# A change to a kernel

A Trainium2 kernel in raw Bass. Each change is traced through the code before it is run; then its result is given, and at the end why.

## The inputs

From the reference program:

~~~python
D_MODEL = 1024
BATCH = 1
SEQ = 1024
DEPTH = 1
DEC_BATCH = 8
DEC_SEQ = 8
PAST_LEN = 8192
PAGE_SIZE = 128
N_META = 16
H_R = 8
HD_R = 64
C_R = H_R * HD_R
D_W_LORA = 64
D_A_LORA = 64
D_G_LORA = 128
P_R = 3 * C_R + D_W_LORA + D_A_LORA + D_G_LORA
LNX_EPS = 64e-5
H_A = 8
H_KV = 4
HD_A = 64
C_A = H_A * HD_A
C_KV = H_KV * HD_A
H_IDX = 8
D_IDX = 64
TOPK_MAX = 256
P_A = C_A + 2 * C_KV + H_IDX * D_IDX + H_IDX + D_IDX
ROPE_THETA = 500000.0
ROT_FRAC = 4
Q_BLOCK = 128
P_G = 2 * D_MODEL
N_IN = P_R + P_A + P_G
D_FF = ((8 * D_MODEL // 3 + 127) // 128) * 128
CONV_W = 3
RMS_EPS = 1e-6
kernel_name = 'hybrid_rwkv7_dsa_step'
~~~

The reference program's inputs, by name, type and shape:

~~~text
x_prompt: float32 [1, 1024, 1024]
x_sample: float32 [8, 8, 1024]
cache_k: float32 [1, 640, 128, 4, 64]
cache_v: float32 [1, 640, 128, 4, 64]
cache_kidx: float32 [1, 640, 128, 64]
state_rwkv: float32 [1, 8, 8, 64, 64]
state_rwkv_shift: float32 [1, 8, 1792]
state_ffn_conv: float32 [1, 8, 2, 2816]
page_table: int32 [8, 64]
meta_tokens: float32 [16, 1024]
norm1_g: float32 [1, 1024]
w_in: float32 [1, 1024, 5448]
rwkv_mu: float32 [1, 1792]
rwkv_w0: float32 [1, 512]
rwkv_w_w2: float32 [1, 64, 512]
rwkv_a0: float32 [1, 512]
rwkv_w_a2: float32 [1, 64, 512]
rwkv_w_g2: float32 [1, 128, 512]
rwkv_k_k: float32 [1, 512]
rwkv_k_a: float32 [1, 512]
rwkv_r_k: float32 [1, 8, 64]
rwkv_lnx_g: float32 [1, 512]
rwkv_lnx_b: float32 [1, 512]
w_br_rwkv: float32 [1, 512, 1024]
w_br_attn: float32 [1, 512, 1024]
w_out: float32 [1, 1024, 1024]
norm2_g: float32 [1, 1024]
w_up: float32 [1, 1024, 5632]
conv_w: float32 [1, 3, 2816]
conv_b: float32 [1, 2816]
w_down: float32 [1, 2816, 1024]
final_norm_g: float32 [1024]
~~~

## The kernel

This version passes the check below. Parts that the changes do not touch are left out, as marked.

~~~python
import concourse.bass as bass
from concourse import mybir
from contextlib import ExitStack
F32 = mybir.dt.float32
I32 = mybir.dt.int32
U32 = mybir.dt.uint32
ALU = mybir.AluOpType
ACT = mybir.ActivationFunctionType
AX = mybir.AxisListType
D = 1024
KD = D // 128
N_META, SEQ = 16, 1024
TP = N_META + SEQ
NSEQ, QS = 8, 8
# ... lines 15 to 19 left out
HD = 64
# ... lines 21 to 230 left out
CH = 64
COLS = [(0, 368), (368, 368), (736, 368)]
def prompt_and_project(nc, I, S, E, T, xT, KX, kx_in, ya_out, ya_dram, PM_dram, shift_out, gates, ident):
# ... lines 234 to 236 left out
    NS = len(SEL)
# ... lines 238 to 241 left out
    with ExitStack() as sc:
        sc.enter_context(nc.cleanup_on_exit())
        def sb(name, shape, dt=F32):
            return sc.enter_context(nc.sbuf_tensor(f"dp_{name}", shape, dt))
# ... lines 246 to 249 left out
        bits, trial, step = (sb(n, [128, NS], I32) for n in ("bits", "trial", "step"))
        count, over, room = (sb(n, [128, NS]) for n in ("count", "over", "room"))
        P = sb("P", [128, 4, TP])
# ... lines 253 to 258 left out
        PACK, part, same = sb("PACK", [128, PW16]), sb("part", [128, 1]), sb("same", [128, 128])
# ... lines 260 to 279 left out
        NQ = len(QB)
        HEADS = [(0, None)] + [(j, h) for j in range(1, NQ) for h in range(8)]
# ... lines 282 to 299 left out
        bank = lambda f: PS[:, (4, 6)[f % 2]] if f < AHEAD else PS[:, 7]
# ... lines 301 to 307 left out
        with nc.Block() as block:
# ... lines 309 to 364 left out
            def _(pe):
# ... lines 366 to 402 left out
                def scores(x):
# ... lines 404 to 406 left out
                    if x == 0:
                        pe.wait_ge(padded, 1)
# ... lines 409 to 461 left out
                for d, (j, p) in enumerate(all_pieces):
                    if d == 4:
                        pe.wait_ge(padded, 1)
# ... lines 465 to 594 left out
            def _(pool):
# ... lines 596 to 610 left out
                for h in range(8):
                    pool.dma_start(P[16 * h:16 * h + 16, 3, :], SCORE[0:16, 0:TP]).then_inc(spread, 16)
# ... lines 613 to 617 left out
            def _(dve):
# ... lines 619 to 701 left out
                def pad():
                    dve.memset(QZ[:, :, :], 0.0)
                    dve.drain()
                    for y in range(2):
                        for g in range(2):
                            half, e = slice(HD * y, HD * y + HD), slice(2 * g, 2 * g + 2)
# ... lines 708 to 712 left out
                    for y in range(2):
                        half = slice(HD * y, HD * y + HD)
# ... lines 715 to 719 left out
                    dve.drain().then_inc(padded, 1)
# ... lines 721 to 775 left out
def sample_scores(nc, I, E, low, KX, SCT, kx_in, ya_out, sent, PM_dram, SC, ident):
    NR = 4 * 4
    with ExitStack() as sc:
        sc.enter_context(nc.cleanup_on_exit())
        def sb(name, shape, dt=F32):
            return sc.enter_context(nc.sbuf_tensor(f"ss_{name}", shape, dt))
# ... lines 782 to 796 left out
        with nc.Block() as block:
            @block.sync
            def _(sp):
# ... lines 800 to 809 left out
                for p in range(4):
                    sp.wait_ge(placed, 4 * p + 4)
                    for t in range(4):
                        rows = SCT[32 * t:32 * t + 16, p % 2].rearrange("p r n -> p (r n)")
                        early, late = SC[16 * p:16 * p + 16, :], SC[64 + 16 * p:64 + 16 * p + 16, :]
                        if t < 2:
                            sp.dma_start(early[:, 2048 * t:2048 * t + 2048], rows).then_inc(sent[p % 2], 16)
                        elif t == 2:
                            sp.dma_start(early[:, 4096:HALF], rows[:, 0:HALF - 4096]).then_inc(sent[p % 2], 16)
                            sp.dma_start(late[:, 0:6144 - HALF], rows[:, HALF - 4096:]).then_inc(sent[p % 2], 16)
                        else:
                            sp.dma_start(late[:, 6144 - HALF:PAST - HALF], rows).then_inc(sent[p % 2], 16)
# ... lines 822 to 828 left out
            def _(act):
                def weave(p):
                    for s in range(2):
# ... lines 832 to 834 left out
                        act.activation(KXI[:, p % 2, :, s, :], KX[s].rearrange("p (o d) -> p o d", d=HD),
                                       ACT.Copy).then_inc(woven, 1)
# ... lines 837 to 852 left out
            def _(pe):
                def own_keys():
                    for p in range(4):
                        for s in range(2):
                            rows = slice(64 * s, 64 * s + 64)
# ... lines 858 to 876 left out
                def dots(r, y):
# ... lines 878 to 882 left out
                    for x in range(2):
                        l = 32 * (2 * y + x) + 8 * (r % 4)
                        for s in range(2):
                            rows, out = slice(64 * s, 64 * s + 64), 64 * (s ^ x)
# ... lines 887 to 942 left out
def rwkv_factors(nc, I, PM_dram, PM, low, F, PL, pats, pats_in, sc_sent):
    PML, wa2, vec = low["PML"], low["wa2"], low["vec"]
    PARTS = [(0, 384), (384, 384), (768, 336)]
# ... lines 946 to 949 left out
    with ExitStack() as sc:
        sc.enter_context(nc.cleanup_on_exit())
        def sb(name, shape, dt=F32):
            return sc.enter_context(nc.sbuf_tensor(f"rf_{name}", shape, dt))
# ... lines 954 to 961 left out
        W0, W1, A0, A1, G0, G1, PC = (
            sc.enter_context(nc.psum_tensor(f"rf_P{i}", [128, 512], F32)) for i in range(7))
# ... lines 964 to 971 left out
        at = lambda u: (u // 4, u % 4, slice(PARTS[u // 4][0], sum(PARTS[u // 4])), PARTS[u // 4][1])
        with nc.Block() as block:
            @block.sync
            def _(sp):
                rows = PM_dram.rearrange("t p n -> p t n")
                sp.dma_start(PM[:, 4:8], rows[:, 4:8]).then_inc(k_in, 16)
                sp.dma_start(keep[:, :], I["keep"]).then_inc(keep_in, 16)
                sp.dma_start(hsum[:, :, :], I["hsum32"]).then_inc(hsum_in, 16)
                sp.dma_start(PM[:, 0:4], rows[:, 0:4]).then_inc(r_in, 16)
                for dst, src in ((hback[:, :, :], I["hback32"]), (g2[:, :], I["w_g2"]), (ones[:, :], I["ones_pair"])):
                    sp.dma_start(dst, src).then_inc(small_in, 16)
                sp.dma_start(PM[:, 8:12], rows[:, 8:12]).then_inc(v_in, 16)
# ... lines 984 to 1033 left out
            def _(act):
# ... lines 1035 to 1057 left out
                for u in range(NV):
# ... lines 1059 to 1066 left out
                    act.activation(F["G"][:, c, cols], PG[u % 2][:, 0:w], ACT.Copy).then_inc(g_read, 1)
# ... lines 1068 to 1132 left out
def rwkv_chunks(nc, I, PM, F, PL, pats, pats_in, M, soon, s_out, ss_out, yr_dram, ya_dram, SC_dram, gates, ident):
    with ExitStack() as sc:
        sc.enter_context(nc.cleanup_on_exit())
        def sb(name, shape, dt=F32):
            return sc.enter_context(nc.sbuf_tensor(f"rc_{name}", shape, dt))
# ... lines 1138 to 1140 left out
        RM, RN = (sb(n, [128, 3, 4, 128]) for n in ("RM", "RN"))
        MV, BK = (sb(n, [128, 4, 4, 128]) for n in ("MV", "BK"))
        Z2 = sb("Z2", [128, 3, 4, CH])
        ZT2, Q2 = (sb(n, [128, 2, 4, CH]) for n in ("ZT2", "Q2"))
        W1, WT, U = (sb(n, [128, 4, CH]) for n in ("W1", "WT", "U"))
        US = sb("US", [128, 4, CH])
        ST = sb("ST", [128, 4, CH])
        SS = sb("SS", [128, 4, NSEQ, CH])
        big, big2 = (sb(n, [128, NSEQ, CH]) for n in ("big", "big2"))
# ... lines 1150 to 1164 stand in the diff
        z_ready, q_done, q_read, z_done = (
# ... lines 1166 to 1176 stand in the diff
        parts = lambda b: [slice(0, 4)] if b == LASTB else [slice(0, 2), slice(2, 4)]
        kept = lambda c: 3 if c == SAMPLE else c % 3
        in_parts = lambda P, n, w: P[:, 0:n * w].rearrange("p (n w) -> p n w", n=n)
        levels = lambda c: 2 if c == SAMPLE else 5
        before = lambda c: sum(levels(x) for x in range(c % 2, c, 2))
        readied = lambda c: before(c) + len(range(c % 2, c, 2))
        row0 = lambda c: TP if c == SAMPLE else CH * (c - 1)
        width = lambda c: 16 if c == SHORT else CH
        def rows(c, g, i, p):
            if c == SHORT:
                return XP[g, i, p, :]
            src = (PM[g, p], PM[g, 12 + p], F["B"][g, p], PM[g, 4 + p], PM[g, 8 + p])[i]
            return src[:, row0(c):row0(c) + CH]
# ... lines 1190 to 1193 left out
        RH, AL, BE, KK, VV = range(5)
        with nc.Block() as block:
            @block.sync
            def _(sp):
                sp.dma_start(SS[:, :, :, :], I["state"]).then_inc(ss_in, 16)
                sp.wait_ge(ss_new, 4)
                sp.dma_start(ss_out, SS[:, :, :, :]).then_inc(soon["sent"], 16)
                for b in range(LASTB):
                    c, w = YC[b]
                    if b == 3:
                        sp.wait_ge(gram, 4 * SHORT)
                        sp.wait_ge(padded, 1)
# ... lines 1206 to 1216 left out
                        sp.wait_ge(y_done, SHORT)
                        sp.dma_start(M["SC"], SC_dram).then_inc(soon["sc_in"], 16)
                    sp.wait_ge(yr_ready, b + 1)
                    sp.dma_start(yr_dram[:, :, c:c + w], F["G"][:, :, c:c + w]).then_inc(
                        yr_out if b < 2 else soon["sent"], 16)
                sp.wait_ge(s_read, 17)
                sp.dma_start(s_out, ST[:, :, :]).then_inc(soon["sent"], 16)
                c, w = YC[LASTB]
                sp.wait_ge(yr_ready, LASTB + 1)
                sp.dma_start(yr_dram[:, :, c:c + w], F["G"][:, :, c:c + w]).then_inc(soon["sent"], 16)
            @block.gpsimd
            def _(pool):
                pool.memset(ST[:, :], 0.0)
                pool.drain().then_inc(started, 1)
                pool.memset(XP[:, :], 0.0)
                pool.drain()
                r, w = row0(SHORT), width(SHORT)
                for i, src in enumerate((PM[:, 0:4], PM[:, 12:16], F["B"], PM[:, 4:8], PM[:, 8:12])):
                    pool.tensor_copy(XP[:, i, :, 0:w], src[:, :, r:r + w])
# ... lines 1236 to 1258 stand in the diff
                def gram_b(n):
# ... lines 1260 to 1279 stand in the diff
                    if l == 0:
                        pe.wait_ge(g_dve, 3 * n + 2)
                    z = lambda g, p: Z2[g, n % 3, p, :]
                    corners(s, 0, lambda g, p: MV[g, kept(n), p, 0:CH], z, False)
                    corners(s, 2 * CH, z, eye, False).then_inc(q_done[s], 1)
                def level_z(n, l):
                    s = n % 2
                    k = before(n) + l
                    pe.wait_ge(q_read[s], k + 1)
                    corners(s, 0, lambda g, p: ZT2[g, s, p, :], lambda g, p: Q2[g, s, p, :], True).then_inc(z_done[s], 1)
                def chain_w(c):
# ... lines 1291 to 1328 stand in the diff
                        pe.wait_ge(ss_read, c)
                    if c > 4:
                        b, stage = divmod(c - 5, 4)
                        if stage == 0:
                            pe.wait_ge(centred, 2 * b + 2)
                        if stage == 1:
# ... lines 1335 to 1376 stand in the diff
                    for n, p in enumerate(range(4)[parts(b)[h]]):
                        last = pe.matmul(P[:, w * n:w * n + w], pairs[:, :], YR[:, p, c:c + w], start=True, stop=True)
                    last.then_inc(mean_done, 1)
                def variance(b, P):
                    w = YC[b][1]
                    pe.wait_ge(squared, min(2 * b + 2, 9))
                    for p in range(4):
                        last = pe.matmul(P[0:8, 0:w], hsum[:, p, :], SQ[:, p, 0:w], start=p == 0, stop=p == 3)
                    last.then_inc(var_done, 1)
                def back(b, h, P):
                    w = YC[b][1]
                    pe.wait_ge(rooted, b + 1)
                    for n, p in enumerate(range(4)[parts(b)[h]]):
                        last = pe.matmul(P[:, w * n:w * n + w], hback[:, p, :], var[:, b % 2, 0:w], start=True, stop=True)
                    last.then_inc(back_done, 1)
                pe.wait_ge(pats_in, 16 * 6)
                pe.wait_ge(started, 1)
                for c in range(-2, NCK):
                    x, n = c + 1, c + 2
                    chain = c >= 0
                    ahead = 0 <= x < NCK and levels(x) > 2
                    new = n < NCK
                    if chain:
# ... lines 1400 to 1458 stand in the diff
                    c, w = YC[b]
                    ps = parts(b)[h]
                    act.wait_ge(centred, 2 * b + h + 1)
                    if b:
                        act.wait_ge(var_done, b)
                    act.activation(SQ[:, ps, 0:w], YR[:, ps, c:c + w], ACT.Square).then_inc(squared, 1)
                def root(b):
                    w = YC[b][1]
                    act.wait_ge(var_read, b + 1)
                    act.activation(var[:, b % 2, 0:w], var[:, b % 2, 0:w], ACT.Sqrt).then_inc(deviated, 1)
                for c in range(-2, NCK):
                    x, n = c + 1, c + 2
                    ahead = 0 <= x < NCK and levels(x) > 2
# ... lines 1472 to 1499 stand in the diff
                root(LASTB)
# ... lines 1501 to 1522 stand in the diff
                    mask = masks[:, MQ + l:MQ + l + 1, :].rearrange("p (a b) n -> p a b n", a=1).to_broadcast([128, 2, 2, CH])
                    dve.tensor_tensor(in_banks(Q2[:, s]), square_of(s), mask, ALU.mult)
                    dve.tensor_copy(in_banks(ZT2[:, s]), turned_of(s))
                    dve.drain().then_inc(q_read[s], 1)
                def level_z(n, l):
                    s = n % 2
                    dve.wait_ge(z_done[s], before(n) + l + 1)
                    z = in_banks(Z2[:, n % 3])
# ... lines 1531 to 1537 stand in the diff
                    dve.drain().then_inc(s_read, 1)
                def spread_sample(p):
                    if p == 0:
                        dve.wait_ge(u_read, SAMPLE + 1)
                        dve.wait_ge(ss_in, 16)
                    for dst, src in ((big, US[:, p:p + 1, :]), (big2, MV[:, kept(SAMPLE), p:p + 1, CH:128])):
                        dve.tensor_tensor(dst[:, :, :], src.to_broadcast([128, NSEQ, CH]), own, ALU.mult)
# ... lines 1545 to 1551 stand in the diff
                    dve.drain().then_inc(ss_new, 1)
                def centre(b, h, P):
                    c, w = YC[b]
                    ps = parts(b)[h]
                    dve.wait_ge(mean_done, 2 * b + h + 1)
                    y = YR[:, ps, c:c + w]
                    dve.scalar_tensor_tensor(y, in_parts(P, ps.stop - ps.start, w), -1.0 / CH, y, ALU.mult, ALU.add)
                    dve.drain().then_inc(centred, 1)
                def variance(b, P):
                    w = YC[b][1]
                    dve.wait_ge(var_done, b + 1)
                    dve.tensor_scalar(var[:, b % 2, 0:w], P[0:8, 0:w], 1.0 / CH, 64e-5, ALU.mult, ALU.add)
                    dve.drain().then_inc(var_read, 1)
# ... lines 1565 to 1569 left out
                def gate(b, h, P):
                    c, w = YC[b]
                    ps = parts(b)[h]
                    n = ps.stop - ps.start
                    dve.wait_ge(back_done, 2 * b + h + 1)
                    z = in_parts((big, big2)[h][:, :, :].rearrange("p b n -> p (b n)"), n, w)
                    dve.tensor_tensor(z, YR[:, ps, c:c + w], in_parts(P, n, w), ALU.mult)
                    dve.drain().then_inc(gated, 1)
                    for i, p in enumerate(range(4)[ps]):
                        dve.scalar_tensor_tensor(z[:, i], z[:, i], lng[:, p:p + 1], F["RKK"][:, p, c:c + w],
                                                 ALU.mult, ALU.add)
                    dve.drain()
                    dve.tensor_tensor(F["G"][:, ps, c:c + w], z, F["G"][:, ps, c:c + w], ALU.mult)
                    if ps.stop == 4:
                        dve.drain().then_inc(yr_ready, 1)
                dve.wait_ge(pats_in, 16 * 6)
                dve.wait_ge(started, 1)
                for c in range(-2, NCK):
                    x, n = c + 1, c + 2
                    chain = c >= 0
                    ahead = 0 <= x < NCK and levels(x) > 2
                    new = n < NCK
                    if ahead:
# ... lines 1593 to 1646 stand in the diff
CUTS = ((0, 0), (0, 7), (1, 4))
W3 = 368
def merge_tiles(base, arena):
    return {
        "HT": base[:, 0:NF * W3].rearrange("p (f n) -> p f n", f=NF),
        "X1": base[:, 8096:11040].rearrange("p (k n) -> p k n", k=KD),
        "XN": base[:, 11040:13984].rearrange("p (k n) -> p k n", k=KD),
        "TQ": base[:, 13984:14368].rearrange("p (a i b q) -> p a i b q", a=2, i=3, b=NSEQ),
        "C": base[:, 14368:15104].rearrange("p (a n) -> p a n", a=2),
# ... lines 1656 to 1658 left out
        "G": arena[:, 7360:8832].rearrange("p (i n) -> p i n", i=4),
# ... lines 1660 to 1668 left out
def tail(nc, I, S, M, soon, gates, yr_dram, ya_dram, v_out, conv_out, y, ident):
# ... lines 1670 to 1672 left out
    with ExitStack() as sc:
        sc.enter_context(nc.cleanup_on_exit())
        def sb(name, shape, dt=F32):
            return sc.enter_context(nc.sbuf_tensor(f"tl_{name}", shape, dt))
        KV, SC, VAL, IDX, YT, G, WM, XR = (M[n] for n in ("KV", "SC", "VAL", "IDX", "YT", "G", "WM", "XR"))
# ... lines 1678 to 1680 left out
        HT, X1, XN, TQ, C, BC, SQ = (M[n] for n in ("HT", "X1", "XN", "TQ", "C", "BC", "SQ"))
# ... lines 1682 to 1686 left out
        TOTAL = sb("TOTAL", [128, W])
        RS = sb("RS", [128, W])
        AL = sb("AL", [128, NF, 2])
# ... lines 1690 to 1707 left out
        P = sb("P", [128, 2, NK])
# ... lines 1709 to 1712 left out
        R0, R1, R2, PSUM_S, K0, K1, PSS, PY = (
            sc.enter_context(nc.psum_tensor(f"tl_P{i}", [128, 512], F32)) for i in range(8))
# ... lines 1715 to 1742 left out
        use = {k: n for n, k in enumerate(order)}
        bank = lambda *k: RB[use[k] % 3]
        col = lambda g: slice(W * g, W * g + W)
        BY_PE, LAST = 2, 6
        sq_before = lambda n: KD * min(n, BY_PE) + (KD - LAST + 1) * max(n - BY_PE, 0)
        row_blocks = [(128 * i, min(128, W - 128 * i)) for i in range(3)]
        with nc.Block() as block:
            @block.sync
            def _(sp):
# ... lines 1752 to 1762 left out
                def load_gate(u):
# ... lines 1764 to 1767 left out
                    sp.dma_start(G[:, u % 4, :], gates[KD * (i % 2) + i // 2][:, col(g)]).then_inc(g_in[u % 4], 16)
# ... lines 1769 to 1835 left out
            def _(pe):
# ... lines 1837 to 1887 left out
                def rows(g):
                    pe.wait_ge(xn_done, 16 * g + 16)
                    for i in range(6):
                        r, n = row_blocks[i // 2]
                        out = take("rows", g, i)
                        for e in range(4):
                            last = pe.transpose(out[0:n, 128 * e:128 * e + 128], XN[:, 4 * (i % 2) + e, r:r + n],
                                                ident[:, :])
                        last.then_inc(turned, 1)
# ... lines 1897 to 1923 left out
                def slot(s):
# ... lines 1925 to 1960 left out
                    if s >= 4 and s % 2 == 0:
                        h = (s - 4) // 2
                        pe.wait_ge(untiled, h + 1)
                        if h:
                            pe.wait_ge(y_done, h)
# ... lines 1966 to 2028 left out
            def _(act):
                def square(i):
# ... lines 2031 to 2038 left out
                    to = TOTAL[:, :] if n >= BY_PE and t == 0 else SQ[:, t % 2, :]
                    act.activation(to, X1[:, t, :], ACT.Square).then_inc(squared, 1)
# ... lines 2041 to 2046 left out
                def rows(g):
                    for i in range(6):
                        r, n = row_blocks[i // 2]
                        act.wait_ge(turned, 6 * g + i + 1)
                        k = 3 * g + i // 2
                        if k:
                            act.wait_ge(y_out[i % 2], 16 * k)
                        act.activation(YROW[0:n, i % 2, :], bank("rows", g, i)[0:n, :], ACT.Copy)
                        act.drain().then_inc(row_read, 1)
                        act.drain().then_inc(freed[use["rows", g, i] % 3], 1)
                def read_a(g, f):
# ... lines 2058 to 2077 left out
                    else:
# ... lines 2079 to 2083 left out
                        act.activation(CL[:, f, 1:, :], q[:, :, QS - 2:QS], ACT.Copy).then_inc(conv_last, 1)
# ... lines 2085 to 2094 left out
                def curve(g, f):
                    i, s = NF * g + f, f % 2
                    act.wait_ge(convolved, i + 1)
                    act.activation(C[:, s, :], C[:, s, :], ACT.Gelu).then_inc(curved, 1)
                def slot(s):
                    if 0 <= s < 32:
                        for n in (2 * s, 2 * s + 1):
# ... lines 2102 to 2104 left out
                            act.activation(KGT[:, n % 4].rearrange("p m c -> p (m c)"), KB[n % 2][:, :],
                                           ACT.Copy).then_inc(evacuated, 1)
# ... lines 2107 to 2193 left out
            def _(dve):
# ... lines 2195 to 2338 left out
                def finish(h):
# ... lines 2340 to 2346 left out
                    dve.drain().then_inc(y_done, 1)
# ... lines 2348 to 2412 left out
def program(nc, I, O, stop=99):
    ctx = ExitStack()
    with ctx:
        def sb(name, shape, dt=F32):
            return ctx.enter_context(nc.sbuf_tensor(name, shape, dt))
# ... lines 2418 to 2424 left out
        SC = scratch("SC_dram", (128, HALF))
# ... lines 2426 to 2430 left out
             "half": at_E[:, 388:389], "pt": sb("pt", [128, 8], I32), "idx": sb("idx", [128, 8], I32)}
# ... lines 2432 to 2435 left out
        SCT = early[:, 4096:8192].rearrange("p (a r n) -> p a r n", a=2, r=4)
# ... lines 2437 to 2442 left out
        with ExitStack() as hold:
            def sh(name, shape):
                return hold.enter_context(nc.sbuf_tensor(name, shape, F32))
# ... lines 2446 to 2454 left out
        M = merge_tiles(base, arena)
        with ExitStack() as hold:
            def sr(name, shape):
                return hold.enter_context(nc.sbuf_tensor(name, shape, F32))
# ... lines 2459 to 2469 left out
    half = HD // 8
# ... lines 2471 to 2480 left out
    row = p % 64
# ... lines 2482 to 2517 left out
    tiles = lambda w: w.reshape(-1, 128, w.shape[1] // 128, 128).transpose(1, 2, 0, 3)
# ... lines 2519 to 2572 left out
~~~

## The check

Each version is built for the chip and then run in the instruction-level simulator with its race detector on. The run must end, and the outputs must be finite and agree with the reference within bounds. A version can fail by a data race, a semaphore race, a deadlock, NaN or inf, wrong values, a read of memory that it has not written, or a refusal by the build. The simulator fills memory that was never written with NaN and refuses most reads of bytes that still belong to an earlier tile.

## Change 1, to the kernel above

~~~diff
--- before.py
+++ after.py
@@ -1150,15 +1150,16 @@
         var = sb("var", [8, 2, 256])
         SQ = sb("SQ", [128, 4, 256])
         LV = sc.enter_context(nc.psum_tensor("rc_LV", [128, 2, 2, 512], F32))
-        G0, G1, C0, C1 = (sc.enter_context(nc.psum_tensor(f"rc_P{i}", [128, 512], F32)) for i in range(4))
+        GB, C = (sc.enter_context(nc.psum_tensor(f"rc_P{i}", [128, 2, 512], F32)) for i in range(2))
+        G = GB[:, :, 0:4 * CH]
         square_of = lambda s: LV[:, s, :, 0:2 * CH].rearrange("p b (e n) -> p b e n", e=2)
         turned_of = lambda s: LV[:, s, :, 2 * CH:4 * CH].rearrange("p b (e n) -> p b e n", e=2)
         in_banks = lambda t: t.rearrange("p (b e) n -> p b e n", b=2)
-        names = ("started", "padded", "gram", "g_dve", "g_act", "w1_done", "w1_read", "wt_read", "u_done",
+        names = ("part", "started", "padded", "gram", "g_dve", "g_act", "w1_done", "w1_read", "wt_read", "u_done",
                  "u_read", "y_done", "y_read", "s_done", "s_read", "spread", "ss_done", "ss_read", "ss_new",
                  "ss_in", "mean_done", "centred", "squared", "var_done", "var_read", "deviated", "rooted", "back_done",
                  "gated", "yr_ready")
-        (started, padded, gram, g_dve, g_act, w1_done, w1_read, wt_read, u_done, u_read, y_done, y_read,
+        (part, started, padded, gram, g_dve, g_act, w1_done, w1_read, wt_read, u_done, u_read, y_done, y_read,
          s_done, s_read, spread, ss_done, ss_read, ss_new, ss_in, mean_done, centred, squared, var_done, var_read,
          deviated, rooted, back_done, gated, yr_ready) = (nc.alloc_semaphore(name=f"rc_{n}") for n in names)
         yr_out = nc.alloc_semaphore(name="rc_yr_out")
@@ -1166,11 +1167,14 @@
             [nc.alloc_semaphore(name=f"rc_{n}{i}") for i in range(2)]
             for n in ("z_ready", "q_done", "q_read", "z_done"))
         MQ, EYE = 12, 17
-        halves = lambda P: P[:, :].rearrange("p (c n) -> p c n", c=4)
-        half = lambda P: P[:, 0:4 * CH].rearrange("p (c n) -> p c n", c=4)
+        halves = lambda P: P.rearrange("p b (e n) -> p b e n", e=2)
+        half = lambda P: P[:, :, 0:2 * CH].rearrange("p b (e n) -> p b e n", e=2)
         SAMPLE, SHORT = 0, 17
         NCK = 18
         HEADS = (slice(0, 64), slice(64, 128))
+        HEAD_OF = [(2 * b + e, b, g) for e in range(2) for b in range(2) for g in range(2)]
+        home = lambda p, g: HEADS[g]
+        crossed = lambda p, g: HEADS[g ^ (p // 2)]
         YR = F["B"]
         YC = [(256 * b, 256) for b in range(4)] + [(1024, R - 1024)]
         LASTB = len(YC) - 1
@@ -1236,23 +1240,15 @@
                 pool.drain().then_inc(padded, 1)
             @block.tensor
             def _(pe):
-                def each(out, lhsT, rhs, n=CH, at=0, step=CH):
-                    for p in range(4):
-                        for g in HEADS:
-                            o = at + step * p
-                            last = pe.matmul(out[g, o:o + n], lhsT(g, p), rhs(g, p), start=True, stop=True)
+                def each(out, held, to, lhsT, rhs, n=CH, at=0, step=CH, start=True, stop=True, loose=False):
+                    for p, b, g in HEAD_OF:
+                        o = at + step * (p % 2)
+                        last = pe.matmul(out[to(p, g), b, o:o + n], lhsT(held(p, g), p), rhs(held(p, g), p),
+                                         start=start and not (loose and p % 2), stop=stop, skip_group_check=loose)
                     return last
-                def corners(s, at, lhsT, rhs, home):
-                    for e in range(2):
-                        for b in range(2):
-                            p = 2 * b + e
-                            for g in range(2):
-                                held, out = HEADS[g], HEADS[g ^ b]
-                                if home:
-                                    held, out = out, held
-                                o = at + CH * e
-                                last = pe.matmul(LV[out, s, b, o:o + CH], lhsT(held, p), rhs(held, p), start=True, stop=True)
-                    return last
+                def corners(s, at, lhsT, rhs, back):
+                    held, to = (home, crossed) if back else (crossed, home)
+                    return each(LV[:, s], held, to, lhsT, rhs, CH, at)
                 eye = lambda g, p: masks[g, EYE, :]
                 of = lambda c, i: lambda g, p: rows(c, g, i, p)
                 both = lambda c: lambda g, p: read_and_erase(c, g, p)
@@ -1260,20 +1256,19 @@
                     if n == SHORT:
                         pe.wait_ge(padded, 1)
                     if n >= 1:
-                        pe.wait_ge(g_dve, 3 * n)
-                    each(G0, of(n, BE), both(n), 128, 0, 128).then_inc(gram, 1)
+                        pe.wait_ge(g_act, n)
+                    each(G, home, crossed, of(n, BE), both(n), 128, 0, 128).then_inc(gram, 1)
                 def gram_t(n):
-                    if n >= 1:
-                        pe.wait_ge(g_act, n)
-                    each(G1, of(n, AL), of(n, BE), CH, 0, 128)
-                    each(G1, of(n, VV), eye, CH, CH, 128).then_inc(gram, 1)
+                    pe.wait_ge(g_dve, 3 * n + 1)
+                    each(G, home, crossed, of(n, AL), of(n, BE), CH, 0, 128)
+                    each(G, home, crossed, of(n, VV), eye, CH, CH, 128).then_inc(gram, 1)
                 def gram_k(n):
-                    pe.wait_ge(g_dve, 3 * n + 1)
-                    each(G0, of(n, KK), both(n), 128, 0, 128).then_inc(gram, 1)
+                    pe.wait_ge(g_dve, 3 * n + 2)
+                    each(G, home, crossed, of(n, KK), both(n), 128, 0, 128).then_inc(gram, 1)
                 def rows_bk(n):
-                    pe.wait_ge(g_dve, 3 * n + 2)
-                    each(G1, of(n, BE), eye, CH, 0, 128)
-                    each(G1, of(n, KK), eye, CH, CH, 128).then_inc(gram, 1)
+                    pe.wait_ge(g_dve, 3 * n + 3)
+                    each(G, home, crossed, of(n, BE), eye, CH, 0, 128)
+                    each(G, home, crossed, of(n, KK), eye, CH, CH, 128).then_inc(gram, 1)
                 def level_q(n, l):
                     s = n % 2
                     pe.wait_ge(z_ready[s], readied(n) + l + 1)
@@ -1291,38 +1286,6 @@
                     i, m = c % 3, kept(c)
                     if c >= 2:
                         pe.wait_ge(s_read, c - 1)
-                    pe.wait_ge(g_dve, 3 * c + 3)
-                    if c > SAMPLE:
-                        for p in range(4):
-                            o = slice(CH * p, CH * p + CH)
-                            for g in HEADS:
-                                pe.matmul(C0[g, o], rows(c, g, AL, p), ST[g, p], start=True, stop=False)
-                            for g in HEADS:
-                                last = pe.matmul(C0[g, o], RN[g, i, p, CH:128], MV[g, m, p, CH:128],
-                                                 start=False, stop=True)
-                        last.then_inc(w1_done, 1)
-                        return
-                    pe.wait_ge(ss_in, 16)
-                    for p in range(4):
-                        for g in HEADS:
-                            pe.matmul(C0[g, CH * p:CH * p + CH], MV[g, m, p, CH:128], RN[g, i, p, CH:128],
-                                      start=True, stop=False, skip_group_check=True)
-                        for b in range(NSEQ):
-                            for g in HEADS:
-                                last = pe.matmul(C0[g, CH * p + 8 * b:CH * p + 8 * b + 8], SS[g, p, b, :],
-                                                 rows(c, g, AL, p)[:, 8 * b:8 * b + 8],
-                                                 start=False, stop=b == NSEQ - 1, skip_group_check=True)
-                    last.then_inc(w1_done, 1)
-                    pe.wait_ge(wt_read, 1)
-                    each(C0, lambda g, p: WT[g, p, :], eye).then_inc(w1_done, 1)
-                def chain_u(c):
-                    pe.wait_ge(w1_read, c + 1)
-                    pe.wait_ge(z_ready[c % 2], readied(c) + levels(c) + 1)
-                    each(C0, lambda g, p: Z2[g, c % 3, p, :], lambda g, p: W1[g, p, :]).then_inc(u_done, 1)
-                def chain_y(c):
-                    i, m = c % 3, kept(c)
-                    u = US if c == SAMPLE else U
-                    pe.wait_ge(u_read, c + 1)
                     if c >= 1:
                         pe.wait_ge(y_read, c)
                     if 1 <= c <= 4:
@@ -1335,42 +1298,77 @@
                             pe.wait_ge(var_read, b + 1)
                         if stage == 2:
                             pe.wait_ge(gated, 2 * b + 2)
+                    if c > SAMPLE:
+                        each(C, home, crossed, of(c, AL), lambda g, p: ST[g, p], stop=False, loose=True).then_inc(part, 1)
+                        return
+                    pe.wait_ge(g_dve, 3 * c + 3)
+                    each(C, crossed, home, lambda g, p: MV[g, m, p, CH:128], lambda g, p: RN[g, i, p, CH:128],
+                         stop=False, loose=True).then_inc(part, 1)
+                def chain_w_rest(c):
+                    i, m = c % 3, kept(c)
+                    pe.wait_ge(part, 2 * c + 1)
+                    if c > SAMPLE:
+                        pe.wait_ge(g_dve, 3 * c + 3)
+                        each(C, crossed, crossed, lambda g, p: RN[g, i, p, CH:128], lambda g, p: MV[g, m, p, CH:128],
+                             start=False, loose=True).then_inc(w1_done, 1)
+                        return
+                    pe.wait_ge(ss_in, 16)
+                    over_states(c, AL, True).then_inc(w1_done, 1)
+                    pe.wait_ge(wt_read, 1)
+                    each(C, home, crossed, lambda g, p: WT[g, p, :], eye).then_inc(w1_done, 1)
+                def over_states(c, kind, stop):
                     for p in range(4):
-                        o = slice(CH * p, CH * p + CH)
-                        for g in HEADS:
-                            pe.matmul(C1[g, o], MV[g, m, p, CH:128], RN[g, i, p, 0:CH],
-                                      start=True, stop=False, skip_group_check=c == SAMPLE)
-                        if c > SAMPLE:
+                        o = CH * (p % 2)
+                        for b in range(NSEQ):
                             for g in HEADS:
-                                pe.matmul(C1[g, o], ST[g, p], rows(c, g, RH, p), start=False, stop=False)
-                        else:
-                            for b in range(NSEQ):
-                                for g in HEADS:
-                                    pe.matmul(C1[g, CH * p + 8 * b:CH * p + 8 * b + 8], SS[g, p, b, :],
-                                              rows(c, g, RH, p)[:, 8 * b:8 * b + 8],
-                                              start=False, stop=False, skip_group_check=True)
-                        for g in HEADS:
-                            last = pe.matmul(C1[g, o], u[g, p, :], RM[g, i, p, 0:CH],
-                                             start=False, stop=True, skip_group_check=c == SAMPLE)
-                    last.then_inc(y_done, 1)
+                                last = pe.matmul(C[g, p // 2, o + 8 * b:o + 8 * b + 8], SS[g, p, b, :],
+                                                 rows(c, g, kind, p)[:, 8 * b:8 * b + 8],
+                                                 start=False, stop=b == NSEQ - 1, skip_group_check=True)
+                    return last
+                def chain_u(c):
+                    pe.wait_ge(w1_read, c + 1)
+                    pe.wait_ge(z_ready[c % 2], readied(c) + levels(c) + 1)
+                    each(C, crossed, crossed, lambda g, p: Z2[g, c % 3, p, :], lambda g, p: W1[g, p, :]).then_inc(u_done, 1)
+                def chain_y(c):
+                    i, m = c % 3, kept(c)
+                    pe.wait_ge(u_read, c + 1)
+                    if c > SAMPLE:
+                        each(C, home, home, lambda g, p: ST[g, p], of(c, RH), stop=False, loose=True).then_inc(part, 1)
+                        return
+                    each(C, crossed, home, lambda g, p: MV[g, m, p, CH:128], lambda g, p: RN[g, i, p, 0:CH],
+                         stop=False, loose=True)
+                    each(C, crossed, home, lambda g, p: US[g, p, :], lambda g, p: RM[g, i, p, 0:CH],
+                         start=False, stop=False, loose=True).then_inc(part, 1)
+                def chain_y_rest(c):
+                    i, m = c % 3, kept(c)
+                    pe.wait_ge(part, 2 * c + 2)
+                    if c == SAMPLE:
+                        over_states(c, RH, True).then_inc(y_done, 1)
+                        return
+                    each(C, crossed, home, lambda g, p: MV[g, m, p, CH:128], lambda g, p: RN[g, i, p, 0:CH],
+                         start=False, stop=False, loose=True)
+                    each(C, crossed, home, lambda g, p: U[g, p, :], lambda g, p: RM[g, i, p, 0:CH],
+                         start=False, loose=True).then_inc(y_done, 1)
                 def chain_s(c):
                     i = kept(c)
                     pe.wait_ge(g_act, c + 1)
-                    for p in range(4):
-                        o = slice(CH * p, CH * p + CH)
-                        for g in HEADS:
-                            pe.matmul(C0[g, o], BK[g, i, p, CH:128], MV[g, i, p, CH:128], start=True, stop=False)
-                        for g in HEADS:
-                            last = pe.matmul(C0[g, o], BK[g, i, p, 0:CH], U[g, p, :], start=False, stop=True)
+                    pe.wait_ge(y_read, c + 1)
+                    each(C, crossed, home, lambda g, p: BK[g, i, p, CH:128], lambda g, p: MV[g, i, p, CH:128], stop=False,
+                         loose=True)
+                    last = each(C, crossed, home, lambda g, p: BK[g, i, p, 0:CH], lambda g, p: U[g, p, :], start=False,
+                                loose=True)
                     last.then_inc(s_done, 1)
                 def sample_state(p):
                     pe.wait_ge(g_act, SAMPLE + 1)
                     pe.wait_ge(y_read, p + 1)
+                    if p:
+                        pe.wait_ge(s_read, p)
                     pe.wait_ge(spread, p + 1)
                     for k, x in enumerate((big, big2)):
-                        for g in HEADS:
-                            last = pe.matmul(C1[g, :], BK[g, kept(SAMPLE), p, CH * k:CH * k + CH],
-                                             x[g].rearrange("k b v -> k (b v)"), start=k == 0, stop=k == 1)
+                        for g in range(2):
+                            held = crossed(p, g)
+                            last = pe.matmul(C[HEADS[g], 0, :], BK[held, kept(SAMPLE), p, CH * k:CH * k + CH],
+                                             x[held].rearrange("k b v -> k (b v)"), start=k == 0, stop=k == 1)
                     last.then_inc(ss_done, 1)
                 def mean(b, h, P):
                     c, w = YC[b]
@@ -1400,59 +1398,65 @@
                         chain_w(c)
                     if ahead:
                         level_q(x, 2)
+                    if chain:
+                        chain_w_rest(c)
                     if new:
                         gram_b(n)
-                        gram_t(n)
                     if chain:
                         chain_u(c)
                     if ahead:
                         level_z(x, 2)
                     if new:
-                        gram_k(n)
-                        level_q(n, 0)
+                        gram_t(n)
                     if chain:
                         chain_y(c)
                     if ahead:
                         level_q(x, 3)
+                    if chain:
+                        chain_y_rest(c)
+                    if new:
+                        gram_k(n)
+                        level_q(n, 0)
                     if c >= 1:
                         chain_s(c)
+                    if ahead:
+                        level_z(x, 3)
                     if 0 <= c < 4:
                         sample_state(c)
+                    if new:
+                        level_z(n, 0)
+                        rows_bk(n)
+                    if ahead:
+                        level_q(x, 4)
                     if c >= 4:
                         b, stage = divmod(c - 4, 4)
                         pe.wait_ge(y_read, c + 1)
+                        pe.wait_ge(s_read, c)
                         if stage == 0:
-                            mean(b, 0, C1)
+                            mean(b, 0, C[:, 0])
                         if stage == 1:
-                            variance(b, C1)
+                            variance(b, C[:, 0])
                         if stage == 2:
-                            back(b, 0, C1)
-                    if new:
-                        level_z(n, 0)
-                    if ahead:
-                        level_z(x, 3)
+                            back(b, 0, C[:, 0])
                     if new:
                         level_q(n, 1)
                     if ahead:
-                        level_q(x, 4)
+                        level_z(x, 4)
                     if new:
-                        rows_bk(n)
                         level_z(n, 1)
                     if c >= 4:
                         b, stage = divmod(c - 4, 4)
                         if stage == 0:
                             pe.wait_ge(centred, 2 * b + 1)
-                            mean(b, 1, C1)
+                            mean(b, 1, C[:, 0])
                         if stage == 2:
                             pe.wait_ge(gated, 2 * b + 1)
-                            back(b, 1, C1)
-                    if ahead:
-                        level_z(x, 4)
-                mean(LASTB, 0, G0)
+                            back(b, 1, C[:, 0])
+                mean(LASTB, 0, LV[:, 1, 0])
                 back(LASTB - 1, 0, LV[:, 0, 0])
                 back(LASTB - 1, 1, LV[:, 0, 1])
-                variance(LASTB, G1)
-                back(LASTB, 0, C1)
+                variance(LASTB, LV[:, 1, 1])
+                back(LASTB, 0, C[:, 0])
             @block.scalar
             def _(act):
                 def squares(b, h):
@@ -1472,28 +1476,28 @@
                     new = n < NCK
                     if c > SAMPLE:
                         act.wait_ge(w1_done, c + 2)
-                        act.activation(W1[:, :, :], half(C0), ACT.Copy).then_inc(w1_read, 1)
+                        act.activation(in_banks(W1[:, :, :]), half(C), ACT.Copy).then_inc(w1_read, 1)
                     if c == SAMPLE:
                         act.wait_ge(w1_done, c + 1)
-                        act.activation(WT[:, :, :], half(C0), ACT.Copy).then_inc(wt_read, 1)
+                        act.activation(in_banks(WT[:, :, :]), half(C), ACT.Copy).then_inc(wt_read, 1)
                         act.wait_ge(w1_done, c + 2)
-                        act.activation(W1[:, :, :], half(C0), ACT.Copy).then_inc(w1_read, 1)
+                        act.activation(in_banks(W1[:, :, :]), half(C), ACT.Copy).then_inc(w1_read, 1)
                     if c >= 0:
                         act.wait_ge(u_done, c + 1)
-                        act.activation((US if c == SAMPLE else U)[:, :, :], half(C0), ACT.Copy).then_inc(u_read, 1)
+                        act.activation(in_banks((US if c == SAMPLE else U)[:, :, :]), half(C), ACT.Copy).then_inc(u_read, 1)
                     if c >= 0:
                         r, w = row0(c), width(c)
                         act.wait_ge(y_done, c + 1)
-                        act.activation(YR[:, :, r:r + w], half(C1)[:, :, 0:w], ACT.Copy).then_inc(y_read, 1)
+                        act.activation(in_banks(YR[:, :, r:r + w]), half(C)[:, :, :, 0:w], ACT.Copy).then_inc(y_read, 1)
+                    if new:
+                        act.wait_ge(gram, 4 * n + 4)
+                        act.activation(in_banks(BK[:, kept(n)]), halves(G), ACT.Copy).then_inc(g_act, 1)
                     if c >= 4:
                         b, stage = divmod(c - 4, 4)
                         if stage == 0:
                             squares(b, 0)
                         if stage == 1:
                             root(b)
-                    if new:
-                        act.wait_ge(gram, 4 * n + 4)
-                        act.activation(BK[:, kept(n)], halves(G1), ACT.Copy).then_inc(g_act, 1)
                     if c >= 4 and c % 4 == 0:
                         squares(c // 4 - 1, 1)
                 squares(LASTB, 0)
@@ -1501,22 +1505,22 @@
             @block.vector
             def _(dve):
                 two = lambda i: masks[:, i:i + 2, :].rearrange("p a n -> p (a n)").rearrange(
-                    "p (o n) -> p o n", o=1).to_broadcast([128, 4, 128])
+                    "p (x y n) -> p x y n", x=1, y=1).to_broadcast([128, 2, 2, 128])
                 one = lambda i: masks[:, i:i + 1, :].to_broadcast([128, 4, CH])
                 own = seqm[:, :].rearrange("p (b a) -> p b a", a=1).to_broadcast([128, NSEQ, CH])
                 kind = lambda n, i: 6 + i if n == SAMPLE else i
                 def gram_b(n):
                     dve.wait_ge(gram, 4 * n + 1)
-                    dve.tensor_tensor(RM[:, n % 3], halves(G0), two(kind(n, 0)), ALU.mult)
+                    dve.tensor_tensor(in_banks(RM[:, n % 3]), halves(G), two(kind(n, 0)), ALU.mult)
                     dve.drain().then_inc(g_dve, 1)
                     dve.tensor_tensor(Z2[:, n % 3], RM[:, n % 3, :, CH:128], one(EYE), ALU.add
                                       ).then_inc(z_ready[n % 2], 1)
                 def gram_t(n):
                     dve.wait_ge(gram, 4 * n + 2)
-                    dve.tensor_tensor(MV[:, kept(n)], halves(G1), two(kind(n, 2)), ALU.mult).then_inc(g_dve, 1)
+                    dve.tensor_tensor(in_banks(MV[:, kept(n)]), halves(G), two(kind(n, 2)), ALU.mult).then_inc(g_dve, 1)
                 def gram_k(n):
                     dve.wait_ge(gram, 4 * n + 3)
-                    dve.tensor_tensor(RN[:, n % 3], halves(G0), two(kind(n, 4)), ALU.mult).then_inc(g_dve, 1)
+                    dve.tensor_tensor(in_banks(RN[:, n % 3]), halves(G), two(kind(n, 4)), ALU.mult).then_inc(g_dve, 1)
                 def level_q(n, l):
                     s = n % 2
                     dve.wait_ge(q_done[s], before(n) + l + 1)
@@ -1531,7 +1535,7 @@
                     dve.tensor_tensor(z, z, square_of(s), ALU.add).then_inc(z_ready[s], 1)
                 def next_state(c):
                     dve.wait_ge(s_done, c)
-                    dve.tensor_tensor(ST[:, :, :], ST[:, :, :], half(C0), ALU.add)
+                    dve.tensor_tensor(in_banks(ST[:, :, :]), in_banks(ST[:, :, :]), half(C), ALU.add)
                     dve.drain()
                     dve.tensor_tensor(ST[:, :, :], ST[:, :, :],
                                       PL[:, :, c - 1:c].to_broadcast([128, 4, CH]), ALU.mult)
@@ -1545,7 +1549,7 @@
                     dve.drain().then_inc(spread, 1)
                 def sample_state(p):
                     dve.wait_ge(ss_done, p + 1)
-                    dve.tensor_tensor(SS[:, p], SS[:, p], C1[:, :].rearrange("p (b v) -> p b v", b=8), ALU.add)
+                    dve.tensor_tensor(SS[:, p], SS[:, p], C[:, 0, :].rearrange("p (b v) -> p b v", b=8), ALU.add)
                     dve.drain().then_inc(ss_read, 1)
                     dve.tensor_tensor(SS[:, p], SS[:, p], PL[:, p, 17:25].rearrange(
                         "p (b a) -> p b a", a=1).to_broadcast([128, NSEQ, CH]), ALU.mult)
@@ -1593,54 +1597,55 @@
                         level_q(x, 2)
                     if new:
                         gram_b(n)
+                    if ahead:
+                        level_z(x, 2)
+                    if new:
                         gram_t(n)
                     if ahead:
-                        level_z(x, 2)
+                        level_q(x, 3)
                     if new:
                         gram_k(n)
                         level_q(n, 0)
                     if 0 <= c < 4:
                         spread_sample(c)
-                    if ahead:
-                        level_q(x, 3)
                     if c >= 1:
                         next_state(c)
+                    if ahead:
+                        level_z(x, 3)
                     if 0 <= c < 4:
                         sample_state(c)
+                    if new:
+                        level_z(n, 0)
+                    if ahead:
+                        level_q(x, 4)
                     if c >= 4:
                         b, stage = divmod(c - 4, 4)
                         if stage == 0:
-                            centre(b, 0, C1)
+                            centre(b, 0, C[:, 0])
                         if stage == 1:
-                            variance(b, C1)
+                            variance(b, C[:, 0])
                         if stage == 2:
-                            gate(b, 0, C1)
-                    if new:
-                        level_z(n, 0)
-                    if ahead:
-                        level_z(x, 3)
+                            gate(b, 0, C[:, 0])
                     if new:
                         level_q(n, 1)
                     if ahead:
-                        level_q(x, 4)
+                        level_z(x, 4)
                     if new:
                         level_z(n, 1)
                     if c >= 4:
                         b, stage = divmod(c - 4, 4)
                         if stage == 0:
-                            centre(b, 1, C1)
+                            centre(b, 1, C[:, 0])
                         if stage == 1:
                             invert(b)
                         if stage == 2:
-                            gate(b, 1, C1)
-                    if ahead:
-                        level_z(x, 4)
-                centre(LASTB, 0, G0)
+                            gate(b, 1, C[:, 0])
+                centre(LASTB, 0, LV[:, 1, 0])
                 gate(LASTB - 1, 0, LV[:, 0, 0])
                 gate(LASTB - 1, 1, LV[:, 0, 1])
-                variance(LASTB, G1)
+                variance(LASTB, LV[:, 1, 1])
                 invert(LASTB)
-                gate(LASTB, 0, C1)
+                gate(LASTB, 0, C[:, 0])
 NF = DFF // 128
 NK = TOPK + TS
 BY_POOL, LISTED, FLIP, F0 = 12, 3, 12, 14
~~~

### Trace

1. The hunks in order.
- 1150: PSUM G0, G1, C0, C1 (one bank each) become GB and C (two banks each); `G` is a 256-column view; semaphore `part` is added.
- 1166: `halves` and `half` become 4-D; `HEAD_OF`, `home`, `crossed` are new.
- 1236 to 1260: `each` takes row and column maps; `corners` is rewritten over it; the grams share G with shifted g_dve/g_act waits.
- 1291 to 1335: the chain is split into `chain_w`/`chain_w_rest` and `chain_y`/`chain_y_rest`, with C shared by all of it.
- 1400: PE order; the tails go to LV and C[:, 0].
- 1472: ACT uses 4-D views, and the BK copy moves ahead of `squares`.
- 1501 to 1593: DVE views and order.

2. PSUM space. LV is 2·2·2 KiB, 4 banks; GB and C are 2 banks each; the total is 8, as before. Gram output goes to `o = 128*(p%2)`, n=128, so columns 0..255, inside one bank. C uses columns 0..127 per bank; `sample_state` and `mean` fill 512 columns of C[:, 0], exactly one bank.

3. Does the half swap stay consistent? `crossed(p,g)=HEADS[g ^ (p//2)]`. Grams run home→crossed, so RM, MV, RN, BK and Z2 are crossed. `level_q` passes back=False: held crossed (MV, Z2), out home, so Q2 and ZT2 are home. `level_z` passes True: held home, out crossed, and it is added to crossed Z2. The layouts agree.

4. Chain for c>0. `chain_w`: AL and ST home → crossed. The rest: RN and MV crossed → crossed. W1 is crossed; `chain_u` Z2, W1 → U crossed. `chain_y`: ST, RH home → home; MV·RN and U·RM crossed → home. `chain_s`: BK·MV and BK·U crossed → home, matching ST and its PL scale. YR is home. All agree.

5. Chain for c=0. MV·RN crossed → home, SS·AL home → home, so WT is home; WT·eye home → crossed gives W1. Y: MV·RN, US·RM → home, SS·RH → home. `sample_state` holds `crossed(p,g)` for BK and big/big2 (made from crossed US, MV) and writes HEADS[g], so SS stays home. `own`, the masks and `eye` were already applied to both halves with swapped LV data in the old code's Q2, and carry no index of the head pair.

6. Are the written-bits right with `start and not (loose and p % 2)`? The order is p=0 (g 0,1), p=2, p=1, p=3. p=0 clears bank 0, both halves; p=2 clears bank 1. p=1 and p=3 then find clear bits and overwrite. The second call, start=False, adds everywhere. This is the Trainium skill's PSUM idiom: `first_mm` only on the first matmul of a bank × quadrant, later groups in disjoint columns. Non-loose calls start each time, but each such output is a single matmul, so a cleared bit costs nothing.

7. Row tiles into one bank × quadrant. The PSUM page says two row tiles must not write there at once. Within a call the map from (bank, half) to row half is one-to-one. Between `chain_w` (row g, column g^1 for p=2,3) and its rest (row g^1) stands `pe.wait_ge(part, 2 * c + 1)`; for y, `2 * c + 2`. `part` gains two per c, one in `chain_w` and one in `chain_y`, in every branch: c=0 gives 1, 2; c=17 gives 35, 36. For c=0, `over_states` follows part 1, and the WT product follows `wt_read`. Other changes of map follow u_read, y_read or s_read. LV switches maps only behind q_read or z_ready.

8. G reuse. `gram_b(n)` waits g_act n; `gram_t` g_dve 3n+1; `gram_k` 3n+2; `rows_bk` 3n+3. DVE increments in gram_b, gram_t, gram_k order, and ACT then reads G at gram 4n+4. Each overwrite has the preceding reader's semaphore; n=0 has no predecessor.

9. C reuse. `chain_w` waits s_read c-1 and y_read c, then ss_read c for c=1..4, and for c>4 centred, var_read or gated by stage. c=5: centred 2, both halves of mean at c=4. c=6: var_read 1. c=7: gated 2. c=8: stage 3 used nothing. The removed g_dve wait in front of AL·ST is harmless: that product reads only PM/XP and ST; g_dve 3c+3 returns before RN. `chain_s` waits y_read c+1; mean waits s_read c; `sample_state(p)` waits s_read p, which `chain_s(p)` feeds, and p=0 has none.

10. Can the new order deadlock? c=-2: n=0 only: grams, q0, z0, rows_bk, q1, z1; DVE mirrors it. Middle c=5 on PE: w, q(6,2), w_rest, gram_b 7, u, z(6,2), gram_t, y, q(6,3), y_rest, gram_k, q(7,0), s, z(6,3), z(7,0), rows_bk, q(6,4), variance, q(7,1), z(6,4), z(7,1). DVE: q2, b, z2, t, q3, k, q(7,0), next_state, z3, z(7,0), q4, variance, q(7,1), z4, z(7,1), invert(0). Every DVE wait on PE names a PE item earlier in its list, and every PE wait on DVE names a DVE item earlier in its list or in an earlier iteration. ACT's BK copy needs rows_bk, issued before the variance, so `root` still follows. At c=4 `squares` follows BK, and mean does not need it. For c=0..3, spread precedes next_state and sample_state on DVE, as PE needs.

11. SBUF reuse. RM/Z2[n%3] of chunk c-1 is overwritten after gram 4n+1, which follows all of chunk c-1 on PE. U is rewritten after u_done c+1, behind `chain_s(c-1)`. ST is written after s_done, behind `chain_y`. DVE read-after-write on Z2: level_z(x,3) and level_z(x,4) have level_q(x,4)'s drain between; level_z(n,0) and (n,1) have level_q(n,1)'s drain.

12. The tail. `mean(LASTB, 0, LV[:, 1, 0])` now overwrites chunk 17's LV. Its last reader is DVE level_z(17,4); `chain_u(17)` waits z_ready for it. Chunk 16's LV[:, 0] is covered by `chain_u(16)`. Width 80 × 4 = 320 columns fits. y_read 18 was awaited at c=17, so YR is complete. `back(LASTB,0,C[:, 0])` waits rooted 5, after DVE's variance(3) read of C.

13. Operand shapes. `two` gives [128,2,2,128] against halves(G) [128,2,2,128]; the mask in `level_q` already has four dims. `next_state` has one PSUM input; ACT and DVE write SBUF fp32. Different row and column halves in one matmul were already used by `corners`. The left-out SP loads wait gram 68, and the printed SC load waits y_done 17; the meanings of both are unchanged.

14. Nothing found fails. The riskiest access is the mixed row-tile accumulation in C, closed by `pe.wait_ge(part, 2 * c + 1)` and `2 * c + 2`; next is the LV tail, closed by `chain_u`'s z_ready wait. The forecast is that the version passes, with some doubt left for unprinted lines that might name old banks.

Verdict before the run: it passes the check (chance of passing: 82 in 100).

### Result

The version passed the check. It also gave the right result on a Trainium2 chip.

## Why change 1 passed

A near version failed with a data race:

~~~text
PsumBankConflict: PSUM bank conflict (core 0): PE WRITE(rc_P1) and the earlier PE WRITE(rc_P1) both use PSUM bank 7, partitions 0-31, and nothing orders them: the earlier instruction is PE instruction #2720 and engine PE is only synchronized with PE instructions through #2675. PSUM collision: two Tensor Engine matmuls from different row tiles (stationary operands at SBUF partitions 64 and 0, tiling mode 64x64) write the same PSUM bank quadrant (partitions 0-63 and 0-63) without ordering. The PE array runs different row tiles of one tiling mode concurrently; on trn2 this is NRT error 1004 (PSUM_COLLISION) at 4 or more fp32 columns per matmul and silently wrong sums at 1-2 columns.
[cut]
~~~

From that version to this one:

~~~diff
--- before.py
+++ after.py
@@ -1156,9 +1156,9 @@
         turned_of = lambda s: LV[:, s, :, 2 * CH:4 * CH].rearrange("p b (e n) -> p b e n", e=2)
         in_banks = lambda t: t.rearrange("p (b e) n -> p b e n", b=2)
-        names = ("started", "padded", "gram", "g_dve", "g_act", "w1_done", "w1_read", "wt_read", "u_done",
+        names = ("part", "started", "padded", "gram", "g_dve", "g_act", "w1_done", "w1_read", "wt_read", "u_done",
                  "u_read", "y_done", "y_read", "s_done", "s_read", "spread", "ss_done", "ss_read", "ss_new",
                  "ss_in", "mean_done", "centred", "squared", "var_done", "var_read", "deviated", "rooted", "back_done",
                  "gated", "yr_ready")
-        (started, padded, gram, g_dve, g_act, w1_done, w1_read, wt_read, u_done, u_read, y_done, y_read,
+        (part, started, padded, gram, g_dve, g_act, w1_done, w1_read, wt_read, u_done, u_read, y_done, y_read,
          s_done, s_read, spread, ss_done, ss_read, ss_new, ss_in, mean_done, centred, squared, var_done, var_read,
          deviated, rooted, back_done, gated, yr_ready) = (nc.alloc_semaphore(name=f"rc_{n}") for n in names)
@@ -1241,10 +1241,9 @@
             @block.tensor
             def _(pe):
-                def each(out, held, to, lhsT, rhs, n=CH, at=0, step=CH, start=True, stop=True, of_e=(0, 1)):
+                def each(out, held, to, lhsT, rhs, n=CH, at=0, step=CH, start=True, stop=True, loose=False):
                     for p, b, g in HEAD_OF:
-                        if p % 2 in of_e:
-                            o = at + step * (p % 2)
-                            last = pe.matmul(out[to(p, g), b, o:o + n], lhsT(held(p, g), p), rhs(held(p, g), p),
-                                             start=start, stop=stop)
+                        o = at + step * (p % 2)
+                        last = pe.matmul(out[to(p, g), b, o:o + n], lhsT(held(p, g), p), rhs(held(p, g), p),
+                                         start=start and not (loose and p % 2), stop=stop, skip_group_check=loose)
                     return last
                 def corners(s, at, lhsT, rhs, back):
@@ -1300,27 +1299,31 @@
                         if stage == 2:
                             pe.wait_ge(gated, 2 * b + 2)
+                    if c > SAMPLE:
+                        each(C, home, crossed, of(c, AL), lambda g, p: ST[g, p], stop=False, loose=True).then_inc(part, 1)
+                        return
                     pe.wait_ge(g_dve, 3 * c + 3)
+                    each(C, crossed, home, lambda g, p: MV[g, m, p, CH:128], lambda g, p: RN[g, i, p, CH:128],
+                         stop=False, loose=True).then_inc(part, 1)
+                def chain_w_rest(c):
+                    i, m = c % 3, kept(c)
+                    pe.wait_ge(part, 2 * c + 1)
                     if c > SAMPLE:
-                        for e in range(2):
-                            each(C, home, crossed, of(c, AL), lambda g, p: ST[g, p], stop=False, of_e=(e,))
-                            last = each(C, crossed, crossed, lambda g, p: RN[g, i, p, CH:128],
-                                        lambda g, p: MV[g, m, p, CH:128], start=False, of_e=(e,))
-                        last.then_inc(w1_done, 1)
+                        pe.wait_ge(g_dve, 3 * c + 3)
+                        each(C, crossed, crossed, lambda g, p: RN[g, i, p, CH:128], lambda g, p: MV[g, m, p, CH:128],
+                             start=False, loose=True).then_inc(w1_done, 1)
                         return
                     pe.wait_ge(ss_in, 16)
+                    over_states(c, AL, True).then_inc(w1_done, 1)
+                    pe.wait_ge(wt_read, 1)
+                    each(C, home, crossed, lambda g, p: WT[g, p, :], eye).then_inc(w1_done, 1)
+                def over_states(c, kind, stop):
                     for p in range(4):
                         o = CH * (p % 2)
-                        for g in range(2):
-                            x = crossed(p, g)
-                            pe.matmul(C[HEADS[g], p // 2, o:o + CH], MV[x, m, p, CH:128], RN[x, i, p, CH:128],
-                                      start=True, stop=False, skip_group_check=True)
                         for b in range(NSEQ):
                             for g in HEADS:
                                 last = pe.matmul(C[g, p // 2, o + 8 * b:o + 8 * b + 8], SS[g, p, b, :],
-                                                 rows(c, g, AL, p)[:, 8 * b:8 * b + 8],
+                                                 rows(c, g, kind, p)[:, 8 * b:8 * b + 8],
                                                  start=False, stop=b == NSEQ - 1, skip_group_check=True)
-                    last.then_inc(w1_done, 1)
-                    pe.wait_ge(wt_read, 1)
-                    each(C, home, crossed, lambda g, p: WT[g, p, :], eye).then_inc(w1_done, 1)
+                    return last
                 def chain_u(c):
                     pe.wait_ge(w1_read, c + 1)
@@ -1329,40 +1332,30 @@
                 def chain_y(c):
                     i, m = c % 3, kept(c)
-                    u = US if c == SAMPLE else U
                     pe.wait_ge(u_read, c + 1)
                     if c > SAMPLE:
-                        for e in range(2):
-                            each(C, crossed, home, lambda g, p: MV[g, m, p, CH:128], lambda g, p: RN[g, i, p, 0:CH],
-                                 stop=False, of_e=(e,))
-                            each(C, home, home, lambda g, p: ST[g, p], of(c, RH), start=False, stop=False, of_e=(e,))
-                            last = each(C, crossed, home, lambda g, p: u[g, p, :], lambda g, p: RM[g, i, p, 0:CH],
-                                        start=False, of_e=(e,))
-                        last.then_inc(y_done, 1)
+                        each(C, home, home, lambda g, p: ST[g, p], of(c, RH), stop=False, loose=True).then_inc(part, 1)
                         return
-                    for p in range(4):
-                        o = CH * (p % 2)
-                        for g in range(2):
-                            x = crossed(p, g)
-                            pe.matmul(C[HEADS[g], p // 2, o:o + CH], MV[x, m, p, CH:128], RN[x, i, p, 0:CH],
-                                      start=True, stop=False, skip_group_check=True)
-                        for b in range(NSEQ):
-                            for g in HEADS:
-                                pe.matmul(C[g, p // 2, o + 8 * b:o + 8 * b + 8], SS[g, p, b, :],
-                                          rows(c, g, RH, p)[:, 8 * b:8 * b + 8],
-                                          start=False, stop=False, skip_group_check=True)
-                        for g in range(2):
-                            x = crossed(p, g)
-                            last = pe.matmul(C[HEADS[g], p // 2, o:o + CH], u[x, p, :], RM[x, i, p, 0:CH],
-                                             start=False, stop=True, skip_group_check=True)
-                    last.then_inc(y_done, 1)
+                    each(C, crossed, home, lambda g, p: MV[g, m, p, CH:128], lambda g, p: RN[g, i, p, 0:CH],
+                         stop=False, loose=True)
+                    each(C, crossed, home, lambda g, p: US[g, p, :], lambda g, p: RM[g, i, p, 0:CH],
+                         start=False, stop=False, loose=True).then_inc(part, 1)
+                def chain_y_rest(c):
+                    i, m = c % 3, kept(c)
+                    pe.wait_ge(part, 2 * c + 2)
+                    if c == SAMPLE:
+                        over_states(c, RH, True).then_inc(y_done, 1)
+                        return
+                    each(C, crossed, home, lambda g, p: MV[g, m, p, CH:128], lambda g, p: RN[g, i, p, 0:CH],
+                         start=False, stop=False, loose=True)
+                    each(C, crossed, home, lambda g, p: U[g, p, :], lambda g, p: RM[g, i, p, 0:CH],
+                         start=False, loose=True).then_inc(y_done, 1)
                 def chain_s(c):
                     i = kept(c)
                     pe.wait_ge(g_act, c + 1)
                     pe.wait_ge(y_read, c + 1)
-                    for e in range(2):
-                        each(C, crossed, home, lambda g, p: BK[g, i, p, CH:128], lambda g, p: MV[g, i, p, CH:128],
-                             stop=False, of_e=(e,))
-                        last = each(C, crossed, home, lambda g, p: BK[g, i, p, 0:CH], lambda g, p: U[g, p, :],
-                                    start=False, of_e=(e,))
+                    each(C, crossed, home, lambda g, p: BK[g, i, p, CH:128], lambda g, p: MV[g, i, p, CH:128], stop=False,
+                         loose=True)
+                    last = each(C, crossed, home, lambda g, p: BK[g, i, p, 0:CH], lambda g, p: U[g, p, :], start=False,
+                                loose=True)
                     last.then_inc(s_done, 1)
                 def sample_state(p):
@@ -1406,4 +1399,6 @@
                     if ahead:
                         level_q(x, 2)
+                    if chain:
+                        chain_w_rest(c)
                     if new:
                         gram_b(n)
@@ -1418,4 +1413,6 @@
                     if ahead:
                         level_q(x, 3)
+                    if chain:
+                        chain_y_rest(c)
                     if new:
                         gram_k(n)
~~~

The weakest place is C, where one bank quadrant accumulates products whose stationary operands sit in different SBUF halves. For c>0, p=2, g=1, AL·ST has `home` rows 64-127 and `crossed` output 0-63; RN·MV has rows 0-63 and the same output. The PSUM skill page says different row tiles may not write one bank at the same time and that software must order them; the message says the same.

The near version issued these products back to back, per `e`, and for the sample chunk MV·RN straight before the SS products. Its message shows two PE writes to rc_P1, bank 7, stationary at partitions 64 and 0, both writing partitions 0-63, unordered. It does not name the statements; likely p=2 or 3 of such a pair, since only there do `home` and `crossed` differ.

Here one whole pass ends in `.then_inc(part, 1)`, and `pe.wait_ge(part, 2 * c + 1)` or `pe.wait_ge(part, 2 * c + 2)` precedes the pass from the other rows. `part` rises once in `chain_w` and once in `chain_y` per chunk, so every value is exact. Splitting the passes leaves two column groups of a bank open; `start and not (loose and p % 2)` lets only p=0 and p=2 clear the bits, and p=1 and p=3 overwrite on clear bits.

The trace in hindsight. Step 7 decided it, with step 6 for the written-bits. One sentence of step 7 is false: "Other changes of map follow u_read, y_read or s_read." For c=0 the change from WT·eye (home rows) to `chain_u` (crossed rows) follows `w1_read`, and the change from `sample_state(2)` or `sample_state(3)`, whose stationary rows are crossed in C's first bank, to the next `chain_w` is held by `ss_read`, since that `chain_w`'s `s_read` wait covers only the `chain_s` issued before. These changes are ordered, so the conclusion stands. The last sentence of step 5 is false about the old code: its swapped data met only the `MQ` masks, while `own`, `eye` and the masks of `two` met unswapped data. That the masks of `two` and `seqm` are alike in both halves was a guess that hangs on left-out contents. The pass settles that for these inputs, and the doubt about unprinted uses of old bank names.

To carry over. When matmuls accumulating into one PSUM bank quadrant take stationary operands from different row tiles of one tiling mode, look for a completion wait or an explicit drain between the passes, and, where the passes leave two column groups of a bank open, check that only the first matmul in each bank quadrant clears the written-bits.
